# A change to a kernel

A Trainium2 kernel in raw Bass. Each change is traced through the code before it is run; then its result is given, and at the end why.

## The inputs

From the reference program:

~~~python
D_MODEL = 1024
BATCH = 1
SEQ = 512
DEPTH = 1
DEC_BATCH = 1
DEC_SEQ = 64
PAST_LEN = 512
CHUNK = 64
HEAD_DIM = 64
A_HEADS = 8
A_BAND = 8
A_WIDTH = A_HEADS * HEAD_DIM
REL_CLIP = 128
B_HEADS = D_MODEL // (2 * HEAD_DIM)
B_QK_WIDTH = B_HEADS * 2 * HEAD_DIM
B_V_WIDTH = B_HEADS * 2 * HEAD_DIM
IN_WIDTH = 3 * A_WIDTH + 2 * B_QK_WIDTH + B_V_WIDTH
IN_SPLITS = (A_WIDTH, 2 * A_WIDTH, 3 * A_WIDTH, 3 * A_WIDTH + B_QK_WIDTH, 3 * A_WIDTH + 2 * B_QK_WIDTH)
D_FF = 4 * D_MODEL
PLE_DIM = 256
Q_BLOCK = 128
NORM_EPS = 1e-6
MASK_VALUE = -1e30
kernel_name = "streaming_hybrid_chunkband_diffattn"
_drawn_inputs = setup_inputs
def setup_inputs(seed: int = 0) -> dict:
    key = jax.random.key(seed)
    ks = jax.random.split(key, 32)
    a_win = min(A_BAND * CHUNK, PAST_LEN)
    nrm = lambda k, shape, scale: jax.random.normal(k, shape, jnp.float32) * scale
    gain = lambda k, shape: 1.0 + 0.01 * jax.random.normal(k, shape, jnp.float32)
    return {
        "x_prompt": nrm(ks[0], (BATCH, SEQ, D_MODEL), 1.0),
        "x_sample": nrm(ks[1], (DEC_BATCH, DEC_SEQ, D_MODEL), 1.0),
        "cache_a_k": nrm(ks[2], (DEPTH, DEC_BATCH, a_win, A_HEADS, HEAD_DIM), 1.0),
        "cache_a_v": nrm(ks[3], (DEPTH, DEC_BATCH, a_win, A_HEADS, HEAD_DIM), 1.0),
        "cache_b_k": nrm(ks[4], (DEPTH, DEC_BATCH, PAST_LEN, B_HEADS, 2, HEAD_DIM), 1.0),
        "cache_b_v": nrm(ks[5], (DEPTH, DEC_BATCH, PAST_LEN, B_HEADS, 2 * HEAD_DIM), 1.0),
        "p_prompt": nrm(ks[6], (DEPTH, BATCH, SEQ, PLE_DIM), 1.0),
        "p_sample": nrm(ks[7], (DEPTH, DEC_BATCH, DEC_SEQ, PLE_DIM), 1.0),
        "w_in": nrm(ks[8], (DEPTH, D_MODEL, IN_WIDTH), D_MODEL ** -0.5),
        "rel_bias": nrm(ks[9], (DEPTH, A_HEADS, 2 * REL_CLIP + 1), 0.1),
        "diff_lambda": nrm(ks[10], (DEPTH, 4, HEAD_DIM), 0.1),
        "diff_subln": gain(ks[11], (DEPTH, 2 * HEAD_DIM)),
        "w_gate": nrm(ks[12], (DEPTH, D_MODEL, 2 * D_MODEL), D_MODEL ** -0.5),
        "w_branch_a": nrm(ks[13], (DEPTH, A_WIDTH, D_MODEL), A_WIDTH ** -0.5),
        "w_branch_b": nrm(ks[14], (DEPTH, B_V_WIDTH, D_MODEL), B_V_WIDTH ** -0.5),
        "w_out": nrm(ks[15], (DEPTH, D_MODEL, D_MODEL), D_MODEL ** -0.5),
        "g_mix_pre": gain(ks[16], (DEPTH, D_MODEL)),
        "g_mix_post": gain(ks[17], (DEPTH, D_MODEL)),
        "g_ffn_pre": gain(ks[18], (DEPTH, D_MODEL)),
        "g_ffn_post": gain(ks[19], (DEPTH, D_MODEL)),
        "w_up": nrm(ks[20], (DEPTH, D_MODEL, D_FF), D_MODEL ** -0.5),
        "w_down": nrm(ks[21], (DEPTH, D_FF, D_MODEL), D_FF ** -0.5),
        "w_ple": nrm(ks[22], (DEPTH, PLE_DIM, D_MODEL), PLE_DIM ** -0.5),
        "g_ple": gain(ks[23], (DEPTH, D_MODEL)),
        "w_ple_gate": nrm(ks[24], (DEPTH, D_MODEL, D_MODEL), D_MODEL ** -0.5),
    }
def setup_inputs(seed=0):
    import zlib
    import numpy as np
    out = dict(_drawn_inputs(seed))
    spreads = {}
    factors = {'rel_bias': 5.884,
     'diff_subln': 41.666,
     'g_mix_pre': 4.543,
     'g_mix_post': 114.045,
     'g_ffn_pre': 176.754,
     'g_ffn_post': 200.0,
     'g_ple': 200.0,
     'cache_a_k': 8.0,
     'cache_a_v': 8.0,
     'cache_b_k': 8.0,
     'cache_b_v': 8.0}
    for name, (base, spread) in spreads.items():
        noise = np.random.default_rng([zlib.crc32(name.encode()), seed]).standard_normal(out[name].shape)
        drawn = base * np.exp(spread * noise) if base else spread * noise
        out[name] = __import__('jax').numpy.asarray(drawn.astype(out[name].dtype))
    for name, factor in factors.items():
        out[name] = (out[name] * factor).astype(out[name].dtype)
    return out
~~~

## The kernel

This version passes the check below. Parts that the changes do not touch are left out, as marked.

~~~python
from contextlib import ExitStack
import concourse.bass as bass
from concourse import mybir
F32, F32R, I32 = mybir.dt.float32, mybir.dt.float32r, mybir.dt.int32
ALU, ACT, AX = mybir.AluOpType, mybir.ActivationFunctionType, mybir.AxisListType
P = 128
EPS = 1e-6
LAM0 = 0.2
MASK = -1e30
RING = 4
PIECE = 512
A_STEPS = [("V4", 0, 1), ("S", 0, 1), ("S", 1, 1), ("K4", 0, 1), ("T", (0, 0), 1), ("T", (0, 1), 1),
           ("OT", 0, 1), ("AV", 0, 1), ("S", 2, 0), ("Tail", 0, 1), ("T", (1, 0), 1), ("T", (1, 1), 1),
           ("CK", 0, 1), ("AV", 1, 1), ("S", 3, 0), ("T", (2, 0), 1), ("T", (2, 1), 1), ("AV", 2, 1),
           ("Sa", 4, 1), ("T", (3, 0), 1), ("Sb", 4, 1), ("T", (3, 1), 1), ("AV", 3, 1),
           ("T", (4, 0), 1), ("T", (4, 1), 1), ("AV", 4, 1)]
B_STEPS = [("V4", 0, 1), ("S", 0, 1), ("K4", 0, 1), ("C", 0, 0), ("S", 1, 2), ("T", (0, 0), 1),
           ("C", 1, 0), ("AV", 0, 0), ("S", 2, 2), ("OT", 0, 1), ("T", (1, 0), 2), ("C", 2, 0), ("S", 3, 1),
           ("AV", 1, 0), ("Tail", 0, 1), ("CK", 0, 2), ("T", (2, 0), 1), ("C", 3, 0), ("AV", 2, 1),
           ("Sa", 4, 0), ("T", (3, 0), 2), ("Sb", 4, 0), ("C", 4, 0), ("AV", 3, 2), ("T", (4, 0), 2),
           ("AV", 4, 1)]
def walk(steps, with_outputs):
    k, turn = 0, 0
    for name, arg, before in steps:
# ... lines 25 to 46 left out
    def mod(self, n):
        assert all(f % n == 0 for _, f in self.terms)
        return self.const % n
# ... lines 50 to 54 left out
def at_least(eng, sem, count):
    v = count.value()
    assert not count.terms or count.const > 0
    if not isinstance(v, int) or v > 0:
        eng.wait_ge(sem, v)
# ... lines 60 to 63 left out
def encoder_layer(nc, x_prompt, x_sample, cache_a_k, cache_a_v, cache_b_k, cache_b_v, p_prompt, p_sample,
# ... lines 65 to 67 left out
    SEQ, D = x_prompt.shape[1:]
    SMP = x_sample.shape[1]
    T = SEQ + SMP
    HALF = T // 2
    QB = SEQ // P + 1
    KB = D // P
    AW = cache_a_k.shape[3] * cache_a_k.shape[4]
    NA = AW // P
    NB = cache_b_k.shape[3]
    NU = NA + NB
    FF = w_up.shape[2]
    FG = FF // D
    REL = rel_bias_reversed.shape[2] // 2
    TW = SEQ + P
# ... lines 82 to 88 left out
    rev = rel_bias_reversed[0]
    BW = P + 2 * REL
    band = nc.dram_tensor("band_bias", [2 * NA, P, BW], F32, kind="Internal").ap()
    PC_GATE = 6 * NU
    PC_BRA = PC_GATE + 2 * 2 * KB
    PC_BRB = PC_BRA + KB
    PC_OUT = PC_BRB + 2 * KB
    PC_PLE = (PC_OUT + 2 * KB, PC_OUT + 2 * KB + KB // 4 + FG * 4 * KB)
    PC_FF = PC_PLE[0] + KB // 4
    PC_PG = PC_PLE[1] + KB // 4
    PC_END = PC_PG + 2 * KB
    PJ_IN = 0
    PJ_GATE = PJ_IN + 3 * NU
    PJ_BRA = PJ_GATE + 2 * KB
    PJ_BRB = PJ_BRA + KB
    PJ_OUT = PJ_BRB + KB
    PJ_PLE = (PJ_OUT + KB, PJ_OUT + KB + KB // 2 + FG * 2 * KB)
    PJ_FF = PJ_PLE[0] + KB // 2
    PJ_PG = PJ_PLE[1] + KB // 2
    N_POST, N_FPRE, N_FPOST, N_PLE = range(4)
    RAW = 6
    Y_AFTER = {m: (2 * m - 8, 2 * m - 7) if m >= KB // 2 else () for m in range(KB)}
    BY_POOL = (0, 1, 3, 5)
    BY_VECTOR = (2, 4, 6, 7)
    A_TURNS, B_TURNS = 15, 10
    TURN_B = A_TURNS * NA - 1
    TURN_END = TURN_B + B_TURNS * NB
    with ExitStack() as ctx:
        def sb(name, shape, dt=F32, stack=ctx):
            return stack.enter_context(nc.sbuf_tensor(name, shape, dt))
        def sem(name):
            return ctx.enter_context(nc.semaphore(name))
        ident, ones = sb("ident", [P, P]), sb("ones", [P, P])
        gcol = sb("gcol", [P, 48])
        G_PRE, G_POST, G_FPRE, G_FPOST, G_PLE, G_SUB, G_SUBL = 0, 8, 16, 24, 32, 40, 41
        neg_half, neg_lam = sb("neg_half", [P, QB]), sb("neg_lam", [P, 1])
        act_hi, act_lo = sb("act_hi", [P, KB, T], F32R), sb("act_lo", [P, KB, T], F32R)
        w_raw = sb("w_raw", [P, RING, PIECE])
        w_hi, w_lo = sb("w_hi", [P, RING, PIECE], F32R), sb("w_lo", [P, RING, PIECE], F32R)
        hT = sb("hT", [P, KB, T])
        small = sb("small", [P, 64])
        ss_x, sq_x, r_x = small[:, 0:5], small[:, 8:13], small[:, 16:21]
        with ExitStack() as start:
            x_tm = sb("x_tm", [P, QB, D], F32, start)
            x_u = sb("x_u", [P, KB, T], F32, start)
            x_sq = [x_u[:, :, :].rearrange("p k t -> p (k t)")[:, D * t:D * t + D] for t in range(QB - 1)]
            x_sq.append(sb("x_sq", [P, D], F32, start)[:, :])
            gain_rows = sb("gain_rows", [41, P], F32, start)
            lam_in = sb("lam_in", [P, 4, 64], F32, start)
            lam_pr = sb("lam_pr", [P, 2, 64], F32, start)
# ... lines 139 to 141 left out
            band_sb = sb("band_sb", [2 * NA, BW], F32, start)
# ... lines 143 to 163 left out
            wide = sb("wide", [P, 2 * KB, T], F32, branch_a)
# ... lines 165 to 177 left out
        proj = [ctx.enter_context(nc.psum_tensor(f"proj{b}", [P, 1024], F32)) for b in range(2)]
        score = ctx.enter_context(nc.psum_tensor("score", [P, 1024], F32))
        turn_out = ctx.enter_context(nc.psum_tensor("turn_out", [P, 1024], F32))
        turn, outp = turn_out[:, 0:512], turn_out[:, 512:1024]
        pair = [score, turn_out]
        X_EARLY = KB - 2
        def x_bank(j):
            return (proj[0], proj[1], turn_out)[j % 3 if j < X_EARLY else 2]
        acc = [p[:, :].rearrange("p (h n) -> p h n", h=2)[:, :, 0:HALF] for p in proj]
        def halves(ap):
            return ap.rearrange("p (h n) -> p h n", h=2)
        w_loaded = [sem(f"w_loaded{s}") for s in range(RING)]
        hi_done, lo_done = sem("hi_done"), sem("lo_done")
        w_used = sem("w_used")
        proj_free = [sem(f"proj_free{b}") for b in range(2)]
        x_loaded = [sem(f"x_loaded{t}") for t in range(QB)]
        rows_loaded, lam_loaded, rel_loaded = sem("rows_loaded"), sem("lam_loaded"), sem("rel_loaded")
        band_made = sem("band_made")
# ... lines 196 to 199 left out
        rows_turned, gains_ready = sem("rows_turned"), sem("gains_ready")
        lam_ready, lam_exped = sem("lam_ready"), sem("lam_exped")
        x_squared, x_mean, x_rooted = sem("x_squared"), sem("x_mean"), sem("x_rooted")
        x_turned, x_kept = sem("x_turned"), [sem("x_kept_even"), sem("x_kept_odd")]
        x_row_ready, u_ready, u_hi, u_split = (sem(n) for n in ("x_row_ready", "u_ready", "u_hi", "u_split"))
        tab_loaded = [sem(f"tab_loaded{b}") for b in range(2)]
        tab_ready = sem("tab_ready")
        ck_loaded, cv_loaded, kv_stored = sem("ck_loaded"), sem("cv_loaded"), sem("kv_stored")
# ... lines 208 to 210 left out
        av_done, out_free = sem("av_done"), sem("out_free")
        o_squared = sem("o_squared")
        o_summed, o_rooted, o_normed = sem("o_summed"), sem("o_rooted"), sem("o_normed")
        early_gates = sem("early_gates")
        br_mixed, m_hi, m_split = sem("br_mixed"), sem("m_hi"), sem("m_split")
        sq_cleared, squared, sq_added = sem("sq_cleared"), sem("squared"), sem("sq_added")
        sum_turned, ms_ready, r_ready = sem("sum_turned"), sem("ms_ready"), sem("r_ready")
# ... lines 218 to 226 left out
        block = ctx.enter_context(nc.Block())
        def rows(i):
            return P if i < QB - 1 else SMP
        def keys(i):
# ... lines 231 to 236 left out
        def block_of(x, n):
            return x[:, bass.ds(n.value(), 1)].rearrange("p a n -> p (a n)")
        def turn_base(u, kind):
            if kind == "A":
                return u * A_TURNS + (-1) if u.const else u
            return (u + (-NA)) * B_TURNS + TURN_B
        @block.sync
        def _(sp):
            def piece(p, src, shaped=None):
                slot = p.mod(RING)
                at_least(sp, lo_done, p + (1 - RING))
                dst = w_raw[:, slot].rearrange("p (k n) -> p k n", n=shaped or P)
                sp.dma_start(dst, src).then_inc(w_loaded[slot], 16)
            def k_half(w, kh, col, n=P, kblocks=4, row0=0):
                return w[bass.ds(row0 + kh * 512, P * kblocks), bass.ds(col, n)].rearrange(
                    "(k p) n -> p k n", p=P)
            for t in range(QB - 1):
                sp.dma_start(x_tm[:, t], xp[P * t:P * t + P]).then_inc(x_loaded[t], 16)
            sp.dma_start(x_tm[0:SMP, QB - 1], xs_d).then_inc(x_loaded[QB - 1], 16)
            for g, at in ((g_mix_pre, 0), (g_mix_post, 8), (g_ffn_pre, 16), (g_ffn_post, 24), (g_ple, 32)):
                sp.dma_start(gain_rows[at:at + 8], g[0].rearrange("(k p) -> k p", p=P)).then_inc(rows_loaded, 16)
            sp.dma_start(gain_rows[40:41], diff_subln).then_inc(rows_loaded, 16)
            sp.dma_start(band_sb[:, P:BW], rev[:, 0:2 * REL]).then_inc(rel_loaded, 16)
            def two_tasks(p0, w, cols):
                for kh in range(2):
                    for j in range(2):
                        piece(Count(p0 + 2 * kh + j), k_half(w, kh, cols[j]))
            def unit_pieces(u0, u, cols):
                for n, base in enumerate(cols):
                    for kh in range(2):
                        piece(u * 6 + (2 * n + kh), k_half(w_in[0], kh, ((u + (-u0)) * P + base).value()))
            a_cols = (2 * AW, AW, 0)
            b_cols = (3 * AW + 2 * NB * P, 3 * AW + NB * P, 3 * AW)
            two_tasks(0, w_in[0], a_cols[0:2])
            for kh in range(2):
                piece(Count(4 + kh), k_half(w_in[0], kh, a_cols[2]))
            sp.dma_start(lam_in[:, :, :], bass.AP(diff_lambda.tensor, 0, [[0, P], [64, 4], [1, 64]])).then_inc(lam_loaded, 16)
            sp.wait_ge(band_made, 1)
            for u in range(NA):
                sp.dma_start(band[2 * u:2 * u + 2], band_sb[2 * u:2 * u + 2].unsqueeze(1).broadcast_to([2, P, BW])
# ... lines 277 to 281 left out
            with sp.Fori(0, NB // 2) as it:
                for v in range(2):
                    unit_pieces(NA, Count(NA + v, [(it, 2)]), b_cols)
            def stage(p0, w, n, kblocks=4, halves_=2):
                per = RING // halves_
                with sp.Fori(0, n // per) as it:
# ... lines 288 to 329 left out
        def _(pool):
# ... lines 331 to 335 left out
            def load_table(u):
                src = bass.AP(band.tensor, 2 * u * P * BW + P, [[BW - 1, P], [P * BW, 2], [1, 2 * REL]])
                pool.dma_start(tab_a[u % 2][:, :, TW - 2 * REL:TW], src).then_inc(tab_loaded[u % 2], 16)
            def finish_table(u):
                pool.wait_ge(tab_loaded[u % 2], 16 * (u // 2 + 1))
                tab, flat = tab_a[u % 2], TW - 2 * REL
                pool.tensor_copy(tab[:, :, 0:flat], tab[:, :, flat:flat + 1].broadcast_to([P, 2, flat])).then_inc(pool_own, 1)
                pool.wait_ge(pool_own, u + 3)
                pool.memset(tab[0:SMP, :, TW - SMP:TW], MASK).then_inc(tab_ready, 1)
            pool.memset(ident[:, :], 0.0).then_inc(pool_own, 1)
            pool.memset(ones[:, :], 1.0)
            pool.memset(neg_half[:, :], -0.5).then_inc(pool_own, 1)
            pool.iota(dist_i[:, :], [[-1, TW]], base=SEQ, channel_multiplier=1).then_inc(dist_made, 1)
            pool.wait_ge(pool_own, 2)
            pool.affine_select(out=ident[:, :], in_=ident[:, :], compare_op=ALU.not_equal, fill=1.0,
                               base=0, pattern=[[-1, P]], channel_multiplier=1).then_inc(consts, 1)
            for t in range(QB):
                n = rows(t)
                pool.wait_ge(x_mean, t + 1)
                pool.tensor_tensor(r_x[0:n, t:t + 1], sq_x[0:n, t:t + 1], neg_half[0:n, 0:1], ALU.pow).then_inc(x_rooted, 1)
            for p in range(RING):
                lo_part(Count(p))
            pool.dma_start(ck[:, :].rearrange("p (j n) -> p j n", n=P), cak[:, 0:P].rearrange("(j p) n -> p j n", p=P)).then_inc(ck_loaded, 16)
            pool.dma_start(cv[:, :].rearrange("p (j n) -> p j n", n=P), cav[:, 0:P].rearrange("(j p) n -> p j n", p=P)).then_inc(cv_loaded, 16)
# ... lines 360 to 366 left out
            for n in range(2, 6):
                lo_part(Count(RING + n))
            def unit(u, kind, next_kind, par, prev):
                steps = A_STEPS if kind == "A" else B_STEPS
                turns = turn_base(u, kind)
                cols = ((u + (0 if kind == "A" else -NA)) * P).value()
                outs = out_a if kind == "A" else out_b
                for name, arg, t in walk(steps, prev is not None):
                    if name == "k" and arg % 4 == 3:
                        lo_part((u + 1) * 6 + (arg // 4 + RING))
                    elif name == "V4" and prev == "B":
                        at_least(pool, o_summed, u + (-NA))
                        pool.tensor_tensor(o_r[:, :], o_ms[:, 1 - par], neg_half[:, :], ALU.pow).then_inc(o_rooted, 1)
                    elif name == "Tail":
                        at_least_alone(pool, turn_free, turns + (t + 1))
                        for src, dst_p, dst_s in ((k_tm, outs[0], outs[2]), (v_tm, outs[1], outs[3])):
                            pool.dma_start(dst_p[:, bass.ds(cols, P)].rearrange("(j p) n -> p j n", p=P),
                                           src[:, 0:QB - 1]).then_inc(kv_stored, 16)
                            pool.dma_start(dst_s[:, bass.ds(cols, P)], src[0:SMP, QB - 1]).then_inc(kv_stored, 16)
                    elif name == "CK" and next_kind:
                        at_least_alone(pool, turned, turns + (t + 1))
                        c = cak if next_kind == "A" else cbk
                        col = ((u + (1 if next_kind == "A" else 1 - NA)) * P).value()
                        pool.dma_start(ck[:, :].rearrange("p (j n) -> p j n", n=P),
                                       c[:, bass.ds(col, P)].rearrange("(j p) n -> p j n", p=P)).then_inc(ck_loaded, 16)
                if next_kind:
                    at_least_alone(pool, av_done, (u + 1) * QB)
                    c = cav if next_kind == "A" else cbv
                    col = ((u + (1 if next_kind == "A" else 1 - NA)) * P).value()
                    pool.dma_start(cv[:, :].rearrange("p (j n) -> p j n", n=P),
                                   c[:, bass.ds(col, P)].rearrange("(j p) n -> p j n", p=P)).then_inc(cv_loaded, 16)
# ... lines 398 to 452 left out
        def _(act):
            def hi_part(p):
                slot = p.mod(RING)
                at_least(act, w_loaded[slot], (p.over(RING) + 1) * 16)
                at_least(act, w_used, p + (1 - RING))
                act.activation(w_hi[:, slot], w_raw[:, slot], ACT.Copy).then_inc(hi_done, 1)
            def square_x(t):
                act.wait_ge(x_loaded[t], 16)
                n = rows(t)
                act.activation(x_sq[t][0:n], x_tm[0:n, t], ACT.Square, accum_out=ss_x[0:n, t:t + 1]).then_inc(x_squared, 1)
            for t in range(QB):
                square_x(t)
            def keep_x(j):
                act.wait_ge(x_turned, j + 1)
                act.activation(hT[:, j], x_bank(j)[:, 0:T], ACT.Copy).then_inc(x_kept[1], 1)
            for j in (1, 3):
                keep_x(j)
                hi_part(Count(j // 2))
            for k in range(KB):
                if k == 1:
                    keep_x(X_EARLY - 1)
                if k == KB // 2:
                    keep_x(KB - 1)
                if k in (2, 3):
                    hi_part(Count(k))
                if k == KB - 1:
                    hi_part(Count(RING))
                    hi_part(Count(RING + 1))
                act.wait_ge(u_ready, k + 1)
                act.activation(act_hi[:, k], x_u[:, k], ACT.Copy).then_inc(u_hi, 1)
            act.wait_ge(lam_ready, 1)
            act.activation(lam_s[:, 2:4], lam_s[:, 0:2], ACT.Exp).then_inc(lam_exped, 1)
            for n in range(2, 6):
                hi_part(Count(RING + n))
            def unit(u, kind, par, prev):
                steps = A_STEPS if kind == "A" else B_STEPS
                turns = turn_base(u, kind)
                def expo(i, m):
                    n, np_, b = keys(i), rows(i), i % 2
                    at_least(act, biased, u * 10 + (2 * i + m + 1))
                    act.activation(prob[b][m][0:np_, 0:n], prob[b][m][0:np_, 0:n], ACT.Exp, scale=-1.0,
                                   bias=neg_max[0:np_, b, m:m + 1],
                                   accum_out=sums[0:np_, b, m:m + 1]).then_inc(exped, 1)
                def square_output(i):
                    np_ = rows(i)
                    at_least(act, out_free, u * QB + (i + 1))
                    act.activation(o_sq[0:np_, i % 2], o_tm[par][0:np_, i], ACT.Square,
                                   accum_out=o_ms[0:np_, par, i:i + 1]).then_inc(o_squared, 1)
                for name, arg, t in walk(steps, prev is not None):
                    if name == "AV" and kind == "B" and arg:
                        square_output(arg - 1)
                    if name == "k" and arg % 4 == 3:
                        hi_part((u + 1) * 6 + (arg // 4 + RING))
                    elif name == "S":
                        expo(arg, 0)
                        expo(arg, 1)
                    elif name in ("Sa", "Sb"):
                        expo(arg, int(name == "Sb"))
                    elif name == "T":
                        i, m = arg
                        at_least(act, turned, turns + (t + 1))
                        if i < QB - 1:
                            act.activation(probT[m][:, 0:P * (i + 1)], turn[:, 0:P * (i + 1)], ACT.Copy).then_inc(turn_free, 1)
                        else:
                            act.activation(probT[m][:, 0:4 * SMP], turn[:, 0:4 * SMP], ACT.Copy)
                            act.activation(probT[m][0:SMP, 4 * SMP:5 * SMP], turn[0:SMP, 4 * SMP:5 * SMP],
                                           ACT.Copy).then_inc(turn_free, 1)
                    elif name in ("V4", "K4"):
                        at_least(act, turned, turns + (t + 1))
                        at_least(act, kv_stored, u * 64)
                        dst = v_tm if name == "V4" else k_tm
                        act.activation(dst[:, 0:QB - 1].rearrange("p j n -> p (j n)"), turn[:, 0:SEQ], ACT.Copy).then_inc(turn_free, 1)
                    elif name == "CK":
                        at_least(act, turned, turns + (t + 1))
                        act.activation(ckT[:, :], turn[:, 0:SEQ], ACT.Copy).then_inc(turn_free, 1)
                    elif name == "OT":
                        at_least(act, turned, turns + (t + 1))
                        out_hi(u + (-1), prev, turn[:, 0:SEQ], slice(0, SEQ))
                    elif name == "Tail" and prev is not None:
                        at_least(act, tail_copied, u)
                        out_hi(u + (-1), prev, turn[:, 2 * P:2 * P + SMP], slice(SEQ, T))
                if kind == "B":
                    square_output(QB - 1)
            def out_hi(u, kind, src, cols):
                dst = out_block(oa_hi if kind == "A" else mid_hi, u, kind, cols)
                if kind == "A":
                    act.activation(dst, src, ACT.Copy).then_inc(o_hi, 1)
                else:
                    act.activation(dst, src, ACT.Copy, scale=gcol[:, G_SUBL:G_SUBL + 1]).then_inc(o_hi, 1)
            for u in range(NA):
                unit(Count(u), "A", u % 2, "A" if u else None)
# ... lines 544 to 550 left out
            def gate(n, p):
                for kh in range(2):
                    hi_part(p + (kh + RING))
                at_least(act, w_used, p + 2)
                b = (n + PJ_GATE).mod(2)
                act.activation(halves(block_of(wide, n)), acc[b], ACT.Sigmoid).then_inc(proj_free[b], 1)
            act.wait_ge(av_done, NU * QB)
            act.wait_ge(out_free, NU * QB)
            act.wait_ge(o_summed, NB)
            gate(Count(3), Count(PC_GATE + 6))
            act.wait_ge(proj_free[(PJ_GATE + 2) % 2], (PJ_GATE + 2) // 2 + 1)
            for n in range(3):
                act.activation(wide[:, n], (vT, kT, qT)[n][0][:, :], ACT.Sigmoid).then_inc(early_gates, 1)
            gate(Count(4), Count(PC_GATE + 8))
            act.wait_ge(turned, TURN_END + 1)
            out_hi(Count(NU - 1), "B", turn[:, 0:SEQ], slice(0, SEQ))
            act.wait_ge(turned, TURN_END + 2)
            out_hi(Count(NU - 1), "B", turn[:, 2 * P:2 * P + SMP], slice(SEQ, T))
            act.wait_ge(kv_stored, 64 * NU)
            gate(Count(5), Count(PC_GATE + 10))
            with act.Fori(0, KB - 3) as it:
                for j in range(2):
                    gate(Count(6 + j, [(it, 2)]), Count(PC_GATE + 12 + 2 * j, [(it, 4)]))
            for k in range(2):
                act.wait_ge(p_turned, k + 1)
                act.activation(pT_hi[:, k], pair[k][:, 0:T], ACT.Copy).then_inc(p_hi, 1)
            with act.Fori(0, KB // RING) as it:
                for j in range(RING):
# ... lines 579 to 688 left out
        def _(dve):
            own = [Count(0)]
            def done(ins):
                ins.then_inc(vec, 1)
                own[0] = own[0] + 1
            def settle():
                at_least(dve, vec, own[0])
            def loop(n, per):
# ... lines 697 to 704 left out
            for b in range(2):
                dve.memset(o_tm[b][SMP:P, QB - 1], 0.0)
                dve.memset(o_ms[SMP:P, b, QB - 1:QB], 0.0)
            for t in range(QB):
                n = rows(t)
                dve.wait_ge(x_squared, t + 1)
                dve.tensor_scalar(sq_x[0:n, t:t + 1], ss_x[0:n, t:t + 1], 1.0 / D, EPS, ALU.mult, ALU.add).then_inc(x_mean, 1)
            def keep_x(j):
                dve.wait_ge(x_turned, j + 1)
                dve.tensor_copy(hT[:, j], x_bank(j)[:, 0:T]).then_inc(x_kept[0], 1)
            for j in range(0, X_EARLY, 2):
                keep_x(j)
            dve.wait_ge(rows_turned, 1)
            done(dve.tensor_copy(gcol[:, 0:41], score[:, 0:41]))
            settle()
            dve.tensor_scalar(gcol[:, G_SUBL:G_SUBL + 1], gcol[:, G_SUB:G_SUB + 1], 1.0 - LAM0, None,
                              ALU.mult).then_inc(gains_ready, 1)
            dve.wait_ge(x_row_ready, 1)
            for k in range(KB + 1):
                if k == KB // 2:
                    keep_x(X_EARLY)
                if k < KB:
                    dve.wait_ge(x_kept[k % 2], k // 2 + 1)
                    dve.scalar_tensor_tensor(out=x_u[:, k], in0=hT[:, k], scalar=gcol[:, G_PRE + k:G_PRE + k + 1],
                                             in1=score[:, 0:T], op0=ALU.mult, op1=ALU.mult).then_inc(u_ready, 1)
                if k:
                    dve.wait_ge(u_hi, k)
                    dve.tensor_tensor(act_lo[:, k - 1], x_u[:, k - 1], act_hi[:, k - 1].bitcast(F32),
                                      ALU.subtract).then_inc(u_split, 1)
                if k == 1:
                    dve.wait_ge(rel_loaded, 16)
                    dve.tensor_copy(band_sb[:, 0:P], band_sb[:, P:P + 1].broadcast_to([2 * NA, P])).then_inc(band_made, 1)
            dve.wait_ge(lam_loaded, 16)
            done(dve.tensor_tensor(lam_pr[:, 0], lam_in[:, 0], lam_in[:, 1], ALU.mult))
            done(dve.tensor_tensor(lam_pr[:, 1], lam_in[:, 2], lam_in[:, 3], ALU.mult))
# ... lines 740 to 751 left out
            done(dve.tensor_tensor(lam_s[:, 0:1], lam_s[:, 3:4], lam_s[:, 2:3], ALU.subtract))
            settle()
            done(dve.tensor_scalar(neg_lam[:, :], lam_s[:, 0:1], -LAM0, None, ALU.add))
            def projected(u, n, gates=False, pieces=None):
                b = (u * 3 + (PJ_IN + n)).mod(2)
                par = u.mod(2)
                at_least(dve, w_used, u * 6 + (pieces or 2 * n + 2))
                dst = (vT, kT, qT)[n][par][:, :]
                if n < 2 or gates:
                    dve.tensor_copy(halves(dst), acc[b]).then_inc(proj_free[b], 1)
                else:
                    dve.tensor_scalar(halves(dst), acc[b], 0.125, None, ALU.mult).then_inc(proj_free[b], 1)
            for n in range(3):
                projected(Count(0), n, pieces=3 + n + n // 2)
            def unit(u, kind, par, prev):
                steps = A_STEPS if kind == "A" else B_STEPS
                turns = turn_base(u, kind)
# ... lines 769 to 836 left out
            def out_lo(u, kind, src, cols):
                hi, lo = (oa_hi, oa_lo) if kind == "A" else (mid_hi, mid_lo)
                hi, lo = out_block(hi, u, kind, cols).bitcast(F32), out_block(lo, u, kind, cols)
                if kind == "A":
                    dve.tensor_tensor(lo, src, hi, ALU.subtract).then_inc(turn_free, 1)
                else:
                    dve.scalar_tensor_tensor(out=lo, in0=src, scalar=gcol[:, G_SUBL:G_SUBL + 1], in1=hi,
                                             op0=ALU.mult, op1=ALU.subtract).then_inc(turn_free, 1)
            for u in range(NA):
                unit(Count(u), "A", u % 2, "A" if u else None)
# ... lines 847 to 853 left out
                leave(it)
            unit(Count(NU - 2), "B", 0, "B")
            unit(Count(NU - 1), "B", 1, "B")
            normalise(Count(NU - 1), 1)
            dve.wait_ge(o_hi, 2 * NU - 1)
            out_lo(Count(NU - 1), "B", turn[:, 0:SEQ], slice(0, SEQ))
            dve.wait_ge(o_hi, 2 * NU)
            out_lo(Count(NU - 1), "B", turn[:, 2 * P:2 * P + SMP], slice(SEQ, T))
            for k in range(2):
                dve.wait_ge(p_hi, k + 1)
                dve.tensor_tensor(pT_lo[:, k], pair[k][:, 0:T], pT_hi[:, k].bitcast(F32), ALU.subtract).then_inc(p_split, 1)
            dve.memset(sq_sum[:, T:QB * P], 0.0).then_inc(sq_cleared, 1)
            dve.wait_ge(early_gates, 3)
            with dve.Fori(0, KB // RING) as it:
                for j in range(RING):
                    at_least(dve, w_used, Count(PC_BRA + j + 1, [(it, RING)]))
                    b = (PJ_BRA + j) % 2
                    w = block_of(wide, Count(j, [(it, RING)]))
                    dve.tensor_tensor(halves(w), acc[b], halves(w), ALU.mult).then_inc(proj_free[b], 1)
            with dve.Fori(0, KB // 2) as it:
                for j in range(2):
# ... lines 875 to 877 left out
                    wa, wb = block_of(wide, n), block_of(wide, n + KB)
                    dve.tensor_tensor(halves(wb), acc[b], halves(wb), ALU.mult).then_inc(proj_free[b], 1)
                    at_least(dve, proj_free[b], Count((PJ_BRB + j) // 2 + 1, [(it, 1)]))
                    dve.tensor_tensor(wa, wa, wb, ALU.add).then_inc(br_mixed, 1)
# ... lines 882 to 988 left out
        def _(pe):
# ... lines 990 to 1009 left out
            def project(*args, **kw):
                for _ in k_steps(*args, **kw):
                    pass
            def unit_steps(u):
                for n in range(3):
                    yield from k_steps(u * 3 + (PJ_IN + n), u * 6 + 2 * n, act_hi, act_lo)
            def two_tasks(n, p, ready, before, between=None):
                tasks = [k_steps(Count(n + j), Count(p + j), act_hi, act_lo, apart=2) for j in range(2)]
                for k in range(KB):
                    pe.wait_ge(ready, before + k + 1)
                    for task in tasks:
                        next(task)
                    if between:
                        between(k)
            def row_matmuls(r, valid):
                for t in range(QB):
                    n = valid(t)
                    last = pe.matmul(score[:, P * t:P * t + rows(t)], r[0:n, t:t + 1].broadcast_to([n, P]),
                                     ident[0:n, 0:rows(t)], start=True, stop=True)
                return last
            pe.wait_ge(consts, 1)
            def turn_x(j, t):
                n = rows(t)
                last = pe.transpose(x_bank(j)[:, P * t:P * t + n], x_tm[0:n, t, P * j:P * j + P], ident[0:n, 0:n])
                if t == QB - 1:
                    last.then_inc(x_turned, 1)
            def turn_block(j, bank_of):
                pe.wait_ge(x_kept[bank_of % 2], bank_of // 2 + 1)
                for t in range(QB):
                    turn_x(j, t)
            for t in range(QB):
                pe.wait_ge(x_loaded[t], 16)
                for j in range(3):
                    turn_x(j, t)
            turn_block(3, 0)
            turn_block(4, 1)
            pe.wait_ge(rows_loaded, 16 * 6)
            pe.transpose(score[:, 0:41], gain_rows[:, :], ident[0:41, 0:41]).then_inc(rows_turned, 1)
            pe.wait_ge(x_rooted, QB)
            pe.wait_ge(gains_ready, 1)
            row_matmuls(r_x, rows).then_inc(x_row_ready, 1)
            turn_block(5, 2)
            for j in (3, 4):
                pe.wait_ge(x_kept[j % 2], j // 2 + 1)
            two_tasks(PJ_IN, 0, u_split, 0, between=lambda k: turn_block(X_EARLY + k, X_EARLY + k - 1) if k < 2 else None)
            project(Count(PJ_IN + 2), Count(4), act_hi, act_lo)
            def unit(u, kind, par, prev):
                steps = A_STEPS if kind == "A" else B_STEPS
                turns = turn_base(u, kind)
                projected = unit_steps(u + 1)
# ... lines 1060 to 1258 left out
def kernel(**inputs):
# ... lines 1260 to 1275 left out
    ins = [nc.dram_tensor(n, arrays[n].shape, mybir.dt.from_np(arrays[n].dtype), kind="ExternalInput").ap() for n in names]
    outs = [nc.dram_tensor(f"out_{i}", sh, F32, kind="ExternalOutput").ap() for i, sh in enumerate(shapes)]
# ... lines 1278 to 1281 left out
~~~

## The check

Each version is built for the chip and then run in the instruction-level simulator with its race detector on. The run must end, and the outputs must be finite and agree with the reference within bounds. A version can fail by a data race, a semaphore race, a deadlock, NaN or inf, wrong values, a read of memory that it has not written, or a refusal by the build. The simulator fills memory that was never written with NaN and refuses most reads of bytes that still belong to an earlier tile.

## Change 1, to the kernel above

~~~diff
--- before.py
+++ after.py
@@ -126,13 +126,12 @@
         w_raw = sb("w_raw", [P, RING, PIECE])
         w_hi, w_lo = sb("w_hi", [P, RING, PIECE], F32R), sb("w_lo", [P, RING, PIECE], F32R)
         hT = sb("hT", [P, KB, T])
-        small = sb("small", [P, 64])
+        small = sb("small", [P, 24])
+        x_row = sb("x_row", [P, T])
         ss_x, sq_x, r_x = small[:, 0:5], small[:, 8:13], small[:, 16:21]
         with ExitStack() as start:
             x_tm = sb("x_tm", [P, QB, D], F32, start)
-            x_u = sb("x_u", [P, KB, T], F32, start)
-            x_sq = [x_u[:, :, :].rearrange("p k t -> p (k t)")[:, D * t:D * t + D] for t in range(QB - 1)]
-            x_sq.append(sb("x_sq", [P, D], F32, start)[:, :])
+            x_sq = sb("x_sq", [P, QB, D], F32, start)
             gain_rows = sb("gain_rows", [41, P], F32, start)
             lam_in = sb("lam_in", [P, 4, 64], F32, start)
             lam_pr = sb("lam_pr", [P, 2, 64], F32, start)
@@ -180,9 +179,9 @@
         turn_out = ctx.enter_context(nc.psum_tensor("turn_out", [P, 1024], F32))
         turn, outp = turn_out[:, 0:512], turn_out[:, 512:1024]
         pair = [score, turn_out]
-        X_EARLY = KB - 2
+        X_EARLY = 4
         def x_bank(j):
-            return (proj[0], proj[1], turn_out)[j % 3 if j < X_EARLY else 2]
+            return (proj[0], proj[1], score, turn_out)[j if j < X_EARLY else 2 + j % 2]
         acc = [p[:, :].rearrange("p (h n) -> p h n", h=2)[:, :, 0:HALF] for p in proj]
         def halves(ap):
             return ap.rearrange("p (h n) -> p h n", h=2)
@@ -201,7 +200,8 @@
         lam_ready, lam_exped = sem("lam_ready"), sem("lam_exped")
         x_squared, x_mean, x_rooted = sem("x_squared"), sem("x_mean"), sem("x_rooted")
         x_turned, x_kept = sem("x_turned"), [sem("x_kept_even"), sem("x_kept_odd")]
-        x_row_ready, u_ready, u_hi, u_split = (sem(n) for n in ("x_row_ready", "u_ready", "u_hi", "u_split"))
+        x_row_ready, g_hi, g_split = sem("x_row_ready"), sem("g_hi"), sem("g_split")
+        first_row_loaded = sem("first_row_loaded")
         tab_loaded = [sem(f"tab_loaded{b}") for b in range(2)]
         tab_ready = sem("tab_ready")
         ck_loaded, cv_loaded, kv_stored = sem("ck_loaded"), sem("cv_loaded"), sem("kv_stored")
@@ -211,7 +211,7 @@
         av_done, out_free = sem("av_done"), sem("out_free")
         o_squared = sem("o_squared")
         o_summed, o_rooted, o_normed = sem("o_summed"), sem("o_rooted"), sem("o_normed")
-        early_gates = sem("early_gates")
+        gated = sem("gated")
         br_mixed, m_hi, m_split = sem("br_mixed"), sem("m_hi"), sem("m_split")
         sq_cleared, squared, sq_added = sem("sq_cleared"), sem("squared"), sem("sq_added")
         sum_turned, ms_ready, r_ready = sem("sum_turned"), sem("ms_ready"), sem("r_ready")
@@ -250,24 +250,27 @@
             def k_half(w, kh, col, n=P, kblocks=4, row0=0):
                 return w[bass.ds(row0 + kh * 512, P * kblocks), bass.ds(col, n)].rearrange(
                     "(k p) n -> p k n", p=P)
+            sp.dma_start(gain_rows[0:8], g_mix_pre[0].rearrange("(k p) -> k p", p=P)).then_inc(first_row_loaded, 16)
             for t in range(QB - 1):
                 sp.dma_start(x_tm[:, t], xp[P * t:P * t + P]).then_inc(x_loaded[t], 16)
+            piece(Count(0), k_half(w_in[0], 0, 2 * AW))
             sp.dma_start(x_tm[0:SMP, QB - 1], xs_d).then_inc(x_loaded[QB - 1], 16)
-            for g, at in ((g_mix_pre, 0), (g_mix_post, 8), (g_ffn_pre, 16), (g_ffn_post, 24), (g_ple, 32)):
-                sp.dma_start(gain_rows[at:at + 8], g[0].rearrange("(k p) -> k p", p=P)).then_inc(rows_loaded, 16)
-            sp.dma_start(gain_rows[40:41], diff_subln).then_inc(rows_loaded, 16)
-            sp.dma_start(band_sb[:, P:BW], rev[:, 0:2 * REL]).then_inc(rel_loaded, 16)
-            def two_tasks(p0, w, cols):
+            def two_tasks(p0, w, cols, done=0):
                 for kh in range(2):
                     for j in range(2):
-                        piece(Count(p0 + 2 * kh + j), k_half(w, kh, cols[j]))
+                        if 2 * kh + j >= done:
+                            piece(Count(p0 + 2 * kh + j), k_half(w, kh, cols[j]))
             def unit_pieces(u0, u, cols):
                 for n, base in enumerate(cols):
                     for kh in range(2):
                         piece(u * 6 + (2 * n + kh), k_half(w_in[0], kh, ((u + (-u0)) * P + base).value()))
             a_cols = (2 * AW, AW, 0)
             b_cols = (3 * AW + 2 * NB * P, 3 * AW + NB * P, 3 * AW)
-            two_tasks(0, w_in[0], a_cols[0:2])
+            two_tasks(0, w_in[0], a_cols[0:2], done=1)
+            for g, at in ((g_mix_post, 8), (g_ffn_pre, 16), (g_ffn_post, 24), (g_ple, 32)):
+                sp.dma_start(gain_rows[at:at + 8], g[0].rearrange("(k p) -> k p", p=P)).then_inc(rows_loaded, 16)
+            sp.dma_start(gain_rows[40:41], diff_subln).then_inc(rows_loaded, 16)
+            sp.dma_start(band_sb[:, P:BW], rev[:, 0:2 * REL]).then_inc(rel_loaded, 16)
             for kh in range(2):
                 piece(Count(4 + kh), k_half(w_in[0], kh, a_cols[2]))
             sp.dma_start(lam_in[:, :, :], bass.AP(diff_lambda.tensor, 0, [[0, P], [64, 4], [1, 64]])).then_inc(lam_loaded, 16)
@@ -349,11 +352,16 @@
             pool.wait_ge(pool_own, 2)
             pool.affine_select(out=ident[:, :], in_=ident[:, :], compare_op=ALU.not_equal, fill=1.0,
                                base=0, pattern=[[-1, P]], channel_multiplier=1).then_inc(consts, 1)
-            for t in range(QB):
+            def root_x(t):
                 n = rows(t)
                 pool.wait_ge(x_mean, t + 1)
                 pool.tensor_tensor(r_x[0:n, t:t + 1], sq_x[0:n, t:t + 1], neg_half[0:n, 0:1], ALU.pow).then_inc(x_rooted, 1)
-            for p in range(RING):
+            for t in range(QB - 1):
+                root_x(t)
+            for p in range(2):
+                lo_part(Count(p))
+            root_x(QB - 1)
+            for p in range(2, RING):
                 lo_part(Count(p))
             pool.dma_start(ck[:, :].rearrange("p (j n) -> p j n", n=P), cak[:, 0:P].rearrange("(j p) n -> p j n", p=P)).then_inc(ck_loaded, 16)
             pool.dma_start(cv[:, :].rearrange("p (j n) -> p j n", n=P), cav[:, 0:P].rearrange("(j p) n -> p j n", p=P)).then_inc(cv_loaded, 16)
@@ -459,27 +467,25 @@
             def square_x(t):
                 act.wait_ge(x_loaded[t], 16)
                 n = rows(t)
-                act.activation(x_sq[t][0:n], x_tm[0:n, t], ACT.Square, accum_out=ss_x[0:n, t:t + 1]).then_inc(x_squared, 1)
-            for t in range(QB):
+                act.activation(x_sq[0:n, t], x_tm[0:n, t], ACT.Square, accum_out=ss_x[0:n, t:t + 1]).then_inc(x_squared, 1)
+            for t in range(QB - 1):
                 square_x(t)
             def keep_x(j):
                 act.wait_ge(x_turned, j + 1)
                 act.activation(hT[:, j], x_bank(j)[:, 0:T], ACT.Copy).then_inc(x_kept[1], 1)
-            for j in (1, 3):
-                keep_x(j)
-                hi_part(Count(j // 2))
+            act.wait_ge(gains_ready, 1)
             for k in range(KB):
-                if k == 1:
-                    keep_x(X_EARLY - 1)
-                if k == KB // 2:
-                    keep_x(KB - 1)
-                if k in (2, 3):
+                if k % 2 == 0:
+                    keep_x(k + 1)
+                if k < RING:
                     hi_part(Count(k))
+                if k == 2:
+                    square_x(QB - 1)
                 if k == KB - 1:
                     hi_part(Count(RING))
                     hi_part(Count(RING + 1))
-                act.wait_ge(u_ready, k + 1)
-                act.activation(act_hi[:, k], x_u[:, k], ACT.Copy).then_inc(u_hi, 1)
+                act.wait_ge(x_kept[k % 2], k // 2 + 1)
+                act.activation(act_hi[:, k], hT[:, k], ACT.Copy, scale=gcol[:, G_PRE + k:G_PRE + k + 1]).then_inc(g_hi, 1)
             act.wait_ge(lam_ready, 1)
             act.activation(lam_s[:, 2:4], lam_s[:, 0:2], ACT.Exp).then_inc(lam_exped, 1)
             for n in range(2, 6):
@@ -551,23 +557,23 @@
             def gate(n, p):
                 for kh in range(2):
                     hi_part(p + (kh + RING))
-                at_least(act, w_used, p + 2)
                 b = (n + PJ_GATE).mod(2)
-                act.activation(halves(block_of(wide, n)), acc[b], ACT.Sigmoid).then_inc(proj_free[b], 1)
+                at_least(act, proj_free[b], (n + (PJ_GATE - b)).over(2) + 1)
+                x = block_of(wide, n)
+                act.activation(x, x, ACT.Sigmoid).then_inc(gated, 1)
             act.wait_ge(av_done, NU * QB)
             act.wait_ge(out_free, NU * QB)
             act.wait_ge(o_summed, NB)
+            for n in range(3):
+                act.wait_ge(proj_free[(PJ_GATE + n) % 2], (PJ_GATE + n) // 2 + 1)
+                act.activation(wide[:, n], (vT, kT, qT)[n][0][:, :], ACT.Sigmoid).then_inc(gated, 1)
             gate(Count(3), Count(PC_GATE + 6))
-            act.wait_ge(proj_free[(PJ_GATE + 2) % 2], (PJ_GATE + 2) // 2 + 1)
-            for n in range(3):
-                act.activation(wide[:, n], (vT, kT, qT)[n][0][:, :], ACT.Sigmoid).then_inc(early_gates, 1)
             gate(Count(4), Count(PC_GATE + 8))
             act.wait_ge(turned, TURN_END + 1)
             out_hi(Count(NU - 1), "B", turn[:, 0:SEQ], slice(0, SEQ))
+            gate(Count(5), Count(PC_GATE + 10))
             act.wait_ge(turned, TURN_END + 2)
             out_hi(Count(NU - 1), "B", turn[:, 2 * P:2 * P + SMP], slice(SEQ, T))
-            act.wait_ge(kv_stored, 64 * NU)
-            gate(Count(5), Count(PC_GATE + 10))
             with act.Fori(0, KB - 3) as it:
                 for j in range(2):
                     gate(Count(6 + j, [(it, 2)]), Count(PC_GATE + 12 + 2 * j, [(it, 4)]))
@@ -705,35 +711,48 @@
             for b in range(2):
                 dve.memset(o_tm[b][SMP:P, QB - 1], 0.0)
                 dve.memset(o_ms[SMP:P, b, QB - 1:QB], 0.0)
-            for t in range(QB):
+            dve.wait_ge(rows_turned, 1)
+            dve.tensor_copy(gcol[:, 0:8], score[:, 0:8]).then_inc(gains_ready, 1)
+            def mean_x(t):
                 n = rows(t)
                 dve.wait_ge(x_squared, t + 1)
                 dve.tensor_scalar(sq_x[0:n, t:t + 1], ss_x[0:n, t:t + 1], 1.0 / D, EPS, ALU.mult, ALU.add).then_inc(x_mean, 1)
             def keep_x(j):
                 dve.wait_ge(x_turned, j + 1)
                 dve.tensor_copy(hT[:, j], x_bank(j)[:, 0:T]).then_inc(x_kept[0], 1)
-            for j in range(0, X_EARLY, 2):
-                keep_x(j)
-            dve.wait_ge(rows_turned, 1)
-            done(dve.tensor_copy(gcol[:, 0:41], score[:, 0:41]))
+            for t in range(QB - 1):
+                mean_x(t)
+            keep_x(0)
+            for k in range(KB):
+                if k % 2 == 0 and k + 2 < KB:
+                    keep_x(k + 2)
+                dve.wait_ge(g_hi, k + 1)
+                dve.scalar_tensor_tensor(out=act_lo[:, k], in0=hT[:, k], scalar=gcol[:, G_PRE + k:G_PRE + k + 1],
+                                         in1=act_hi[:, k].bitcast(F32), op0=ALU.mult, op1=ALU.subtract).then_inc(g_split, 1)
+                if k == 2:
+                    mean_x(QB - 1)
+            dve.wait_ge(rows_turned, 2)
+            done(dve.tensor_copy(gcol[:, 8:41], turn[:, 8:41]))
             settle()
             dve.tensor_scalar(gcol[:, G_SUBL:G_SUBL + 1], gcol[:, G_SUB:G_SUB + 1], 1.0 - LAM0, None,
                               ALU.mult).then_inc(gains_ready, 1)
             dve.wait_ge(x_row_ready, 1)
-            for k in range(KB + 1):
-                if k == KB // 2:
-                    keep_x(X_EARLY)
-                if k < KB:
-                    dve.wait_ge(x_kept[k % 2], k // 2 + 1)
-                    dve.scalar_tensor_tensor(out=x_u[:, k], in0=hT[:, k], scalar=gcol[:, G_PRE + k:G_PRE + k + 1],
-                                             in1=score[:, 0:T], op0=ALU.mult, op1=ALU.mult).then_inc(u_ready, 1)
-                if k:
-                    dve.wait_ge(u_hi, k)
-                    dve.tensor_tensor(act_lo[:, k - 1], x_u[:, k - 1], act_hi[:, k - 1].bitcast(F32),
-                                      ALU.subtract).then_inc(u_split, 1)
-                if k == 1:
-                    dve.wait_ge(rel_loaded, 16)
-                    dve.tensor_copy(band_sb[:, 0:P], band_sb[:, P:P + 1].broadcast_to([2 * NA, P])).then_inc(band_made, 1)
+            done(dve.tensor_copy(x_row[:, :], score[:, 0:T]))
+            settle()
+            dve.wait_ge(rel_loaded, 16)
+            dve.tensor_copy(band_sb[:, 0:P], band_sb[:, P:P + 1].broadcast_to([2 * NA, P])).then_inc(band_made, 1)
+            def projected(u, n, gates=False, pieces=None):
+                b = (u * 3 + (PJ_IN + n)).mod(2)
+                par = u.mod(2)
+                at_least(dve, w_used, u * 6 + (pieces or 2 * n + 2))
+                dst = (vT, kT, qT)[n][par][:, :]
+                if n < 2 or gates:
+                    dve.tensor_tensor(halves(dst), acc[b], halves(x_row[:, :]), ALU.mult).then_inc(proj_free[b], 1)
+                else:
+                    dve.scalar_tensor_tensor(out=halves(dst), in0=acc[b], scalar=0.125, in1=halves(x_row[:, :]),
+                                             op0=ALU.mult, op1=ALU.mult).then_inc(proj_free[b], 1)
+            for n in range(2):
+                projected(Count(0), n, pieces=3 + n)
             dve.wait_ge(lam_loaded, 16)
             done(dve.tensor_tensor(lam_pr[:, 0], lam_in[:, 0], lam_in[:, 1], ALU.mult))
             done(dve.tensor_tensor(lam_pr[:, 1], lam_in[:, 2], lam_in[:, 3], ALU.mult))
@@ -752,17 +771,7 @@
             done(dve.tensor_tensor(lam_s[:, 0:1], lam_s[:, 3:4], lam_s[:, 2:3], ALU.subtract))
             settle()
             done(dve.tensor_scalar(neg_lam[:, :], lam_s[:, 0:1], -LAM0, None, ALU.add))
-            def projected(u, n, gates=False, pieces=None):
-                b = (u * 3 + (PJ_IN + n)).mod(2)
-                par = u.mod(2)
-                at_least(dve, w_used, u * 6 + (pieces or 2 * n + 2))
-                dst = (vT, kT, qT)[n][par][:, :]
-                if n < 2 or gates:
-                    dve.tensor_copy(halves(dst), acc[b]).then_inc(proj_free[b], 1)
-                else:
-                    dve.tensor_scalar(halves(dst), acc[b], 0.125, None, ALU.mult).then_inc(proj_free[b], 1)
-            for n in range(3):
-                projected(Count(0), n, pieces=3 + n + n // 2)
+            projected(Count(0), 2)
             def unit(u, kind, par, prev):
                 steps = A_STEPS if kind == "A" else B_STEPS
                 turns = turn_base(u, kind)
@@ -854,16 +863,28 @@
                 leave(it)
             unit(Count(NU - 2), "B", 0, "B")
             unit(Count(NU - 1), "B", 1, "B")
+            def gate(n, p):
+                at_least(dve, w_used, p + 2)
+                b = (n + PJ_GATE).mod(2)
+                dve.tensor_tensor(halves(block_of(wide, n)), acc[b], halves(x_row[:, :]), ALU.mult).then_inc(proj_free[b], 1)
             normalise(Count(NU - 1), 1)
+            dve.wait_ge(av_done, NU * QB)
+            gate(Count(3), Count(PC_GATE + 6))
+            gate(Count(4), Count(PC_GATE + 8))
             dve.wait_ge(o_hi, 2 * NU - 1)
             out_lo(Count(NU - 1), "B", turn[:, 0:SEQ], slice(0, SEQ))
+            gate(Count(5), Count(PC_GATE + 10))
             dve.wait_ge(o_hi, 2 * NU)
             out_lo(Count(NU - 1), "B", turn[:, 2 * P:2 * P + SMP], slice(SEQ, T))
+            dve.wait_ge(kv_stored, 64 * NU)
+            with dve.Fori(0, KB - 3) as it:
+                for j in range(2):
+                    gate(Count(6 + j, [(it, 2)]), Count(PC_GATE + 12 + 2 * j, [(it, 4)]))
             for k in range(2):
                 dve.wait_ge(p_hi, k + 1)
                 dve.tensor_tensor(pT_lo[:, k], pair[k][:, 0:T], pT_hi[:, k].bitcast(F32), ALU.subtract).then_inc(p_split, 1)
             dve.memset(sq_sum[:, T:QB * P], 0.0).then_inc(sq_cleared, 1)
-            dve.wait_ge(early_gates, 3)
+            dve.wait_ge(gated, 2 * KB)
             with dve.Fori(0, KB // RING) as it:
                 for j in range(RING):
                     at_least(dve, w_used, Count(PC_BRA + j + 1, [(it, RING)]))
@@ -1028,31 +1049,35 @@
                                      ident[0:n, 0:rows(t)], start=True, stop=True)
                 return last
             pe.wait_ge(consts, 1)
+            pe.wait_ge(first_row_loaded, 16)
+            pe.transpose(score[:, 0:8], gain_rows[0:8, :], ident[0:8, 0:8]).then_inc(rows_turned, 1)
             def turn_x(j, t):
                 n = rows(t)
                 last = pe.transpose(x_bank(j)[:, P * t:P * t + n], x_tm[0:n, t, P * j:P * j + P], ident[0:n, 0:n])
                 if t == QB - 1:
                     last.then_inc(x_turned, 1)
-            def turn_block(j, bank_of):
-                pe.wait_ge(x_kept[bank_of % 2], bank_of // 2 + 1)
-                for t in range(QB):
-                    turn_x(j, t)
+            pe.wait_ge(gains_ready, 1)
             for t in range(QB):
                 pe.wait_ge(x_loaded[t], 16)
-                for j in range(3):
+                for j in range(X_EARLY):
                     turn_x(j, t)
-            turn_block(3, 0)
-            turn_block(4, 1)
-            pe.wait_ge(rows_loaded, 16 * 6)
-            pe.transpose(score[:, 0:41], gain_rows[:, :], ident[0:41, 0:41]).then_inc(rows_turned, 1)
-            pe.wait_ge(x_rooted, QB)
-            pe.wait_ge(gains_ready, 1)
-            row_matmuls(r_x, rows).then_inc(x_row_ready, 1)
-            turn_block(5, 2)
-            for j in (3, 4):
-                pe.wait_ge(x_kept[j % 2], j // 2 + 1)
-            two_tasks(PJ_IN, 0, u_split, 0, between=lambda k: turn_block(X_EARLY + k, X_EARLY + k - 1) if k < 2 else None)
+            def in_between(k):
+                for j in ((4, 5), (6,), (7,), (), (), (), (), ())[k]:
+                    pe.wait_ge(x_kept[j % 2], j // 2)
+                    for t in range(QB):
+                        turn_x(j, t)
+                if k == 4:
+                    for b in range(2):
+                        pe.wait_ge(x_kept[b], KB // 2)
+                    pe.wait_ge(rows_loaded, 16 * 5)
+                    pe.transpose(turn[:, 0:41], gain_rows[:, :], ident[0:41, 0:41]).then_inc(rows_turned, 1)
+                    pe.wait_ge(x_rooted, QB)
+                    row_matmuls(r_x, rows).then_inc(x_row_ready, 1)
+            for b in range(2):
+                pe.wait_ge(x_kept[b], 1)
+            two_tasks(PJ_IN, 0, g_split, 0, between=in_between)
             project(Count(PJ_IN + 2), Count(4), act_hi, act_lo)
+            pe.wait_ge(gains_ready, 2)
             def unit(u, kind, par, prev):
                 steps = A_STEPS if kind == "A" else B_STEPS
                 turns = turn_base(u, kind)
~~~

### Trace

1. Hunks in order.
- `small` shrinks to 24 columns, `x_row` [P, T] is new, and `x_u` goes. `x_sq` becomes [P, QB, D].
- `X_EARLY` is 4. `x_bank` gives proj0, proj1, score, turn_out, then score and turn_out by parity.
- Semaphores: `u_*` and `early_gates` go. `g_hi`, `g_split`, `first_row_loaded` and `gated` come.
- sync: the first gain row and piece 0 move early, the other gains later.
- gpsimd: `root_x(4)` falls between `lo_part(1)` and `lo_part(2)`.
- scalar: `act_hi` comes from hT times the gain. The gates run in place on `wide`.
- vector: `act_lo` is made directly, `x_row` scales the projections, and new `gate` calls write `wide`.
- tensor: a gain transpose comes first. `in_between` turns blocks 4 to 7, then gains and row factors.

2. Algebra. T is 576 and QB is 5. Before, the operand was h·g·r. Now `act_hi` plus `act_lo` is h·g, and r is applied per token in `projected` and `gate`. `halves(x_row[:, :])` is [P, 2, 288], the shape of `acc[b]`. The factor r does not depend on the contracted feature, so the product is the same. The 0.125 of n=2 is kept, and `gates=True` takes the plain product.

3. First gains. The tensor queue waits `first_row_loaded` 16, transposes into `score[:, 0:8]`, and waits `gains_ready` 1 before any block enters score. Vector copies after `rows_turned` 1. Does vector later read gcol with no wait on its own copy? It waits `g_hi` k+1. Scalar raised that after `gains_ready` 1, so the copy has completed.

4. Block turns. Blocks 0 to 3 fill four separate tensors.
- k=0: block 4 waits `x_kept[0]` 2 (blocks 0 and 2 kept, score free). Block 5 waits `x_kept[1]` 2 (1 and 3 kept, turn_out free).
- k=1: block 6 waits `x_kept[0]` 3. k=2: block 7 waits `x_kept[1]` 3.

The accumulators start after both counts reach 1, so proj0 and proj1 are free. No bank is rewritten while it is read.

5. Circular wait? Vector at k=2 does `keep_x(4)`, needing `x_turned` 5. The tensor queue gives it after `g_split` 1 and `x_kept[0]` 2, both issued by vector at k=0. Block 5 needs scalar's `keep_x(3)`, at scalar k=2, needing only `x_turned` 4. Vector k=4 needs `x_turned` 7, which follows `g_split` 2 and `x_kept[0]` 3. Scalar k=6 needs `x_turned` 8, which follows `g_split` 3. Everything advances.

6. Weight pieces. Scalar does `hi_part(0)` to `hi_part(3)` at k=0..3. At k=7, pieces 4 and 5 need `w_used` 1 and 2, available after the tensor queue's k=3. On gpsimd, `root_x(4)` stands before `lo_part(2)` and needs `x_mean` 5. Vector gives it at k=2, after scalar's `square_x(4)`. Neither needs piece 2's low part. Early piece 0 loads column `2 * AW`, equal to `a_cols[0]`. `done=1` skips exactly that piece.

7. Middle of the two tasks, k=4. `x_kept` 4 on both sides frees score and turn_out. `rows_loaded` is 16·5: four gains plus the sublayer gain. Row 0 was waited before. `x_rooted` 5 covers all of `r_x`. Vector copies `turn[:, 8:41]`, settles, then `score[:, 0:T]` to `x_row`, and settles. So `x_row` is written before its first read.

8. Can score be overwritten before that copy ends? `gains_ready` 2 fires earlier and does not protect it. Task 2 needs bank 0, which vector frees in `projected(Count(0), 0)`, after the settle. The bank wait is in left-out `k_steps`, but that reuse already depended on it. `turn` is guarded by the settle before `gains_ready` 2.

9. First projections. `w_used` 3 and 4 match the end of tasks 0 and 1. The default 6 matches the third. The first two now precede the lambda work. Would vT or kT share bytes with `lam_in`? The allocation lines are left out, so no printed line shows it. `band_made` follows `x_row_ready` and needs only pieces 0 to 5, so the sync queue's `band_made` wait ends.

10. Storage. `ss_x`, `sq_x` and `r_x` end at column 21, inside 24. Other users of `small` would be in left-out lines. Persistent growth is 2304 − 160 = 2144 bytes per partition. The start group falls by 18432 + 4096 − 20480 = 2048. The total cannot be formed.

11. Early gates. PJ_GATE is 36. Scalar waits proj_free[0] 19, [1] 19 and [0] 20, exactly tasks 36, 37 and 38. `vT`, `kT` and `qT` with index 0 match NU = 12, even. Unit 11 already converts pieces through 72 + 4 + 5 = 81, so these waits need no later gate.

12. Later gates. Gate 3 is task 39, bank 1, and the wait is 38/2 + 1 = 20. Gate 4 waits for 21 on bank 0. Gate 5 uses pieces 82 and 83, converted at the top of scalar's gate 3. For it vector waits `w_used` 84, before `o_hi` 24. Scalar's gate 5 needs `w_used` 84 and vector's result, then does the tail. The tensor queue needs only the first `out_lo` release for the tail and gate 3's release for task 41, so either order there advances.

13. In-place sigmoid: vector writes `wide`, raises `proj_free`, and scalar waits for that count. `gated` ends at 3 + 3 + 2·5 = 16, as `2 * KB` asks. Vector reads `wide` only after it.

14. Overlaid bytes of `wide`. The old order waited `kv_stored` 768 before gate 5. Now vector writes `wide[:, 5]` before its `kv_stored` wait. Does block 5, bytes 11520 to 13823, cover `k_tm` or `v_tm`? Their placement is left out, so a race is possible but not shown. Blocks 3 and 4 were never behind that wait. Vector waits `av_done` 60, and `normalise` follows the squares. Blocks 6 to 15 stay behind the wait, and scalar inherits it through `proj_free`.

15. Operands. Each new vector product has one PSUM input and one SBUF input, and the `act_lo` operation has two SBUF inputs starting at partition 0. That meets the one-PSUM-input rule of the Trainium skill's "PSUM — Partial Sum Buffer". Scalar takes its gain as a [P, 1] scale, which its page allows.

16. Weighing: counts, banks and values close. The riskiest new access is vector's write of `wide[:, 5]` ahead of `kv_stored`, with unseen placement. For the startup path, the riskiest is the `x_row` copy from score, closed by the settle before `projected` frees bank 0. The forecast is a pass, with a data race as the main alternative.

Verdict before the run: it passes the check (chance of passing: 75 in 100).

### Result

The version passed the check.

## Why change 1 passed

A near version deadlocked:

~~~text
DeadlockException: Deadlock detected!
simulate(): machine quiescent with 64 timeline(s) still parked — deadlock:
  core 0 I-1268: parked on SemWait { wait: SyncWait { sync_type: semaphore, id: 132, ant_name: Some("x_turned"), wait_mode: sem_ge_imm, wait_value: Some(6), wait_reg: None }, receive_overhead_ns: 8 }
  core 0 I-3032: parked on SemWait { wait: SyncWait { sync_type: semaphore, id: 132, ant_name: Some("x_turned"), wait_mode: sem_ge_imm, wait_value: Some(5), wait_reg: None }, receive_overhead_ns: 7 }
[cut]
~~~

From that version to this one:

~~~diff
--- before.py
+++ after.py
@@ -353,9 +353,14 @@
             pool.affine_select(out=ident[:, :], in_=ident[:, :], compare_op=ALU.not_equal, fill=1.0,
                                base=0, pattern=[[-1, P]], channel_multiplier=1).then_inc(consts, 1)
-            for t in range(QB):
+            def root_x(t):
                 n = rows(t)
                 pool.wait_ge(x_mean, t + 1)
                 pool.tensor_tensor(r_x[0:n, t:t + 1], sq_x[0:n, t:t + 1], neg_half[0:n, 0:1], ALU.pow).then_inc(x_rooted, 1)
-            for p in range(RING):
+            for t in range(QB - 1):
+                root_x(t)
+            for p in range(2):
+                lo_part(Count(p))
+            root_x(QB - 1)
+            for p in range(2, RING):
                 lo_part(Count(p))
             pool.dma_start(ck[:, :].rearrange("p (j n) -> p j n", n=P), cak[:, 0:P].rearrange("(j p) n -> p j n", p=P)).then_inc(ck_loaded, 16)
@@ -473,5 +478,6 @@
                 if k % 2 == 0:
                     keep_x(k + 1)
-                    hi_part(Count(k // 2))
+                if k < RING:
+                    hi_part(Count(k))
                 if k == 2:
                     square_x(QB - 1)
~~~

The easiest place to break was gpsimd's startup order. Each engine runs its own stream in order, so a wait blocks all work behind it.

In the near version gpsimd ran `for t in range(QB):` before any `lo_part`. It therefore waited for `x_mean` 5 before making the first low weight parts. Vector raises that count in `mean_x(QB - 1)`, which at k == 2 stands behind `keep_x(4)` and its wait for `x_turned` 5. Tensor finishes block 4 in `in_between(0)`, reached only after `next(task)` on both first tasks, which use weight pieces 0 and 1. Those low parts were behind gpsimd's wait, which closed the cycle.

The message shows waits for `x_turned` 5 and 6. They are likely vector's `keep_x(4)` and scalar's `keep_x(5)`. The gpsimd and tensor ends are cut, and the weight wait in `k_steps` is left out.

This version runs `for p in range(2): lo_part(Count(p))` before `root_x(QB - 1)`. Block 4 can then be turned, vector reaches `mean_x(QB - 1)`, and gpsimd goes on to pieces 2 and 3. The old kernel computed all five means before its first `keep_x`, so its single rooting loop was safe. The decisive rule comes from the code's program order and waits.

On a chip. No chip run of this version is shown, and a pass in the simulator leaves that open.

The trace in hindsight. The forecast was right. Step 6 decided it, by noting that `root_x(4)` stands before `lo_part(2)` and that neither side of its wait needs piece 2's low part. It did not state that `mean_x(QB - 1)` sits behind `keep_x(4)`, and step 5 left the low parts of pieces 0 and 1 out of the route to `x_turned` 5, so the protecting order was only partly explained. Step 16 named other places as the riskiest.

Steps 6, 8 and 9 rested partly on the left-out `k_steps`, and step 11 on the left-out part of `walk`. The pass settles step 14's doubt in the simulator only: no race was reported for `wide[:, 5]` ahead of `kv_stored`. It also settles step 10's open space total for the build.

To carry over. When a change splits a startup reduction and moves its last part behind other work on one engine, trace every consumer's queue, and check that no work needed to reach that last part stands behind the consumer's wait for it.
